# A change to a kernel

A Trainium2 kernel in Tile for eight cores. Each change is traced through the code before it is run; then its result is given, and at the end why.

## The inputs

From the reference program:

~~~python
D_MODEL = 1024
BATCH = 1
SEQ = 512
DEPTH = 2
GRID_W = 64
CTX_LEN = 256
HEAD_DIM = 64
ATTN_DIM = D_MODEL // 2
N_Q_HEADS = ATTN_DIM // HEAD_DIM
N_KV_HEADS = N_Q_HEADS // 4
Q_PER_KV = N_Q_HEADS // N_KV_HEADS
KV_DIM = N_KV_HEADS * HEAD_DIM
GMLP_DIM = D_MODEL - ATTN_DIM
GMLP_GROUP_DIM = 128
N_GMLP_GROUPS = GMLP_DIM // GMLP_GROUP_DIM
CHUNK = 128
MIX_DIM = ATTN_DIM + GMLP_DIM
IN_DIM = ATTN_DIM + 2 * KV_DIM + 2 * GMLP_DIM
FF_DIM = 4 * D_MODEL
Q_BLOCK = 128
ROPE_THETA = 10000.0
EPS = 1e-6
N_MOD = 6
kernel_name = "hybrid_gmlp_gqa_prefix_dit"
_drawn_inputs = setup_float32
def setup_float32(seed: int = 0) -> dict:
    key = jax.random.key(0)
    ks = jax.random.split(key, 17)
    f32 = jnp.float32
    nrm = lambda k, shape, s: (jax.random.normal(k, shape, f32) * s)
    gain = lambda k, shape: 1.0 + 0.02 * jax.random.normal(k, shape, f32)
    return {
        "x": nrm(ks[0], (BATCH, SEQ, D_MODEL), 1.0),
        "c": nrm(ks[1], (BATCH, D_MODEL), 1.0),
        "ctx": nrm(ks[2], (BATCH, CTX_LEN, D_MODEL), 1.0),
        "c_ctx": nrm(ks[3], (D_MODEL,), 1.0),
        "w_mod": nrm(ks[4], (DEPTH, D_MODEL, N_MOD * D_MODEL), D_MODEL ** -0.5),
        "b_mod": nrm(ks[5], (DEPTH, N_MOD * D_MODEL), 0.02),
        "norm1_g": gain(ks[6], (DEPTH, D_MODEL)),
        "w_in": nrm(ks[7], (DEPTH, D_MODEL, IN_DIM), D_MODEL ** -0.5),
        "q_norm_g": gain(ks[8], (DEPTH, HEAD_DIM)),
        "k_norm_g": gain(ks[9], (DEPTH, HEAD_DIM)),
        "gmlp_norm_g": gain(ks[10], (DEPTH, GMLP_DIM)),
        "w_spatial": nrm(ks[11], (DEPTH, N_GMLP_GROUPS, CHUNK, CHUNK), CHUNK ** -0.5),
        "b_spatial": gain(ks[12], (DEPTH, N_GMLP_GROUPS, CHUNK)),
        "w_out": nrm(ks[13], (DEPTH, MIX_DIM, D_MODEL), MIX_DIM ** -0.5),
        "norm2_g": gain(ks[14], (DEPTH, D_MODEL)),
        "w_ff1": nrm(ks[15], (DEPTH, D_MODEL, FF_DIM), D_MODEL ** -0.5),
        "w_ff2": nrm(ks[16], (DEPTH, FF_DIM, D_MODEL), FF_DIM ** -0.5),
    }
def setup_float32(seed=0):
    import zlib
    import numpy as np
    out = dict(_drawn_inputs(seed))
    spreads = {}
    factors = {'ctx': 3.367,
     'norm1_g': 4.145,
     'q_norm_g': 8.0,
     'k_norm_g': 8.0,
     'gmlp_norm_g': 7.095,
     'b_spatial': 7.271,
     'norm2_g': 2.863}
    for name, (base, spread) in spreads.items():
        noise = np.random.default_rng([zlib.crc32(name.encode()), seed]).standard_normal(out[name].shape)
        drawn = base * np.exp(spread * noise) if base else spread * noise
        out[name] = __import__('jax').numpy.asarray(drawn.astype(out[name].dtype))
    for name, factor in factors.items():
        out[name] = (out[name] * factor).astype(out[name].dtype)
    return out
def setup_inputs():
    return {k: jnp.asarray(v).astype(jnp.bfloat16) for k, v in setup_float32(0).items()}
~~~

## The kernel

This version passes the check below.

~~~python
import einops
import numpy as np
import concourse.bass as bass
from concourse import mybir
BF = mybir.dt.bfloat16
F32 = mybir.dt.float32
ACTF = mybir.ActivationFunctionType
ALU = mybir.AluOpType
AX = mybir.AxisListType
ALL = ("core_a", "core_b", "hbm")
GROUPS = [list(range(8))]
EPS = 1e-6
def input_shard_spec():
    return {
        "w_ff1": (None, None, ALL),
        "w_ff2": (None, ALL, None),
        "w_spatial": (None, ("core_a", "core_b"), None, None),
        "b_spatial": (None, ("core_a", "core_b"), None),
        "gmlp_norm_g": (None, ("core_a", "core_b")),
    }
class Dyn:
    def __init__(self, size, **start):
        self.size, self.start = size, start
class Ref:
    def __init__(self, tile, chain, ids, whole=False):
        self.tile, self.chain, self.ids, self.whole = tile, chain, ids, whole
    def _next(self, step, ids, whole=False):
        return Ref(self.tile, self.chain + [step], ids, self.whole or whole)
    def __getitem__(self, key):
        keys = key if isinstance(key, tuple) else (key,)
        whole = False
        plain = []
        for k in keys:
            if isinstance(k, (slice, int)):
                plain.append(k)
            else:
                whole = True
                plain.append(slice(0, k.size))
        dyn = any(isinstance(k, Dyn) for k in keys)
        def step(a, eng):
            if not dyn:
                return a[key]
            return a[tuple(bass.ds(k.start[eng], k.size) if isinstance(k, Dyn) else k for k in keys)]
        return self._next(step, self.ids[tuple(plain)], whole)
    def rearrange(self, pattern, **kw):
        return self._next(lambda a, eng: a.rearrange(pattern, **kw), einops.rearrange(self.ids, pattern, **kw))
    def unsqueeze(self, d):
        return self._next(lambda a, eng: a.unsqueeze(d), np.expand_dims(self.ids, d))
    def broadcast_to(self, shape):
        return self._next(lambda a, eng: a.broadcast_to(shape), np.broadcast_to(self.ids, shape))
    def real(self, eng=None):
        a = self.tile.real()
        for step in self.chain:
            a = step(a, eng)
        return a
    def mask(self):
        t = self.tile
        m = np.zeros(t.free, bool)
        if self.whole:
            m[:] = True
        else:
            m[np.unique(self.ids[0]) % t.free] = True
        first, last = self.ids.reshape(self.ids.shape[0], -1)[[0, -1], 0] // t.free
        return int(first), int(last), m
    @property
    def n(self):
        return int(np.prod(self.ids.shape[1:]))
class Tile:
    def __init__(self, prog, pool, shape, dt, name, tag, bufs):
        self.pool, self.shape, self.dt, self.name, self.tag, self.bufs = pool, shape, dt, name, tag, bufs
        self.psum = pool is prog.psum
        self.free = int(np.prod(shape[1:]))
        self.ap = None
        self.writes, self.reads, self.users = [], [], 0
        self.ids = np.arange(shape[0] * self.free, dtype=np.int32).reshape(shape)
    def __getitem__(self, key):
        return Ref(self, [], self.ids)[key] if key != slice(None) else Ref(self, [lambda a, eng: a[:]], self.ids)
    def real(self):
        if self.ap is None:
            kw = dict(name=self.name)
            if self.tag:
                kw.update(tag=self.tag, bufs=self.bufs)
            self.ap = self.pool.tile(self.shape, self.dt, **kw)
        return self.ap
class Op:
    def __init__(self, eng, emit, dur, lat):
        self.eng, self.emit, self.dur, self.lat = eng, emit, dur, lat
        self.deps, self.outs, self.tiles, self.banks = {}, [], set(), ()
        self.start = self.end = None
        self.xfer = 0.0
        self.load = False
        self.release = 0.0
        self.bias = 0.0
        self.ins = None
class Engine:
    def __init__(self, prog, name, nc_engine):
        self.prog, self.name, self.e = prog, name, nc_engine
    def __getattr__(self, method):
        def call(*args, **kw):
            return self.prog.record({self.name: getattr(self.e, method)}, method, args, kw)
        return call
class Choice:
    def __init__(self, *engines):
        self.engines = engines
    def tensor_copy(self, *args):
        return self.engines[0].prog.record(
            {e.name: e.e.copy if e.name == "ACT" else e.e.tensor_copy for e in self.engines}, "tensor_copy", args, {})
    def tensor_tensor(self, *args):
        return self.engines[0].prog.record({e.name: e.e.tensor_tensor for e in self.engines}, "tensor_tensor", args, {})
class Program:
    def __init__(self, tc, psum):
        self.tc, self.psum, self.ops = tc, psum, []
        self.bias, self.window, self.filler = 0.0, 5, None
    def tile(self, pool, shape, dt, name, tag="", bufs=1):
        return Tile(self, pool, list(shape), dt, name, tag, bufs)
    def touch(self, op, ref, write):
        t = ref.tile
        lo, hi, m = ref.mask()
        op.tiles.add(t)
        for o, l, h, mm in t.writes + (t.reads if write else []):
            if o is not op and l <= hi and lo <= h and (mm & m).any():
                op.deps[o] = True
        (t.writes if write else t.reads).append((op, lo, hi, m))
    def cost(self, eng, method, refs, outs, kw):
        n = max([r.n for r in refs] or [1])
        if method == "dma_start":
            return 0.6
        if eng == "PE":
            return max(0.027, outs[0].n / 1900)
        if eng == "DVE":
            mode = 1.0
            if not any(r.tile.psum for r in refs):
                small = all(r.tile.dt == BF for r in refs)
                if method == "tensor_tensor" and small:
                    mode = 2.0
                if method in ("tensor_copy", "tensor_scalar", "memset"):
                    mode = 4.0 if small else 2.0
            elif method == "tensor_copy" and all(r.tile.dt == BF for r in refs):
                mode = 2.0
            if method == "reciprocal":
                mode = 0.15
            columns = sum(r.n == 1 for r in refs) if method in ("tensor_scalar", "scalar_tensor_tensor") else 0
            return 0.07 + n / 960 / mode + 0.058 * columns
        if eng == "ACT":
            slow = 0.0 if any(r.tile.psum for r in refs if r not in outs) else 0.038
            return 0.055 + n / 1200 + slow + (0.09 if "accum_out" in kw or isinstance(kw.get("scale"), Ref) else 0)
        return 0.03 + n / (1150 if method in ("tensor_copy", "memset") else 390)
    def record(self, engines, method, args, kw):
        refs = [a for a in list(args) + list(kw.values()) if isinstance(a, Ref)]
        outs = [kw["out"]] if "out" in kw else [args[0]]
        outs = [o for o in outs if isinstance(o, Ref)]
        if "accum_out" in kw:
            outs.append(kw["accum_out"])
        reads = [r for r in refs if not any(r is o for o in outs)]
        alts = {e: self.cost(e, method, refs, outs, kw) for e in engines}
        eng = min(alts, key=alts.get)
        def emit():
            real = [a.real(op.eng) if isinstance(a, Ref) else a for a in args]
            rkw = {k: (a.real(op.eng) if isinstance(a, Ref) else a) for k, a in kw.items()}
            return engines[op.eng](*real, **rkw)
        op = Op(eng, emit, alts[eng], 0.2 if eng == "PE" else 0.14)
        op.alts = alts
        if eng == "PE":
            op.cols, op.rows = outs[0].n, args[1].ids.shape[0]
        for r in reads:
            self.touch(op, r, False)
        op.banks = tuple({r.tile for r in reads if r.tile.psum})
        for o in outs:
            self.touch(op, o, True)
            if eng == "PE":
                last = getattr(o.tile, "last_pe", None)
                if last is not None:
                    op.deps[last] = True
                o.tile.last_pe = op
        op.bias = self.bias
        self.ops.append(op)
        return op
    def load(self, engine, out, in_, nbytes, after=None, paced=False, release=0.0):
        op = self.record({engine.name: engine.e.dma_start}, "dma_start", (), dict(out=out, in_=in_))
        op.xfer, op.lat, op.release = nbytes / 360e3, 1.5, release
        if after is not None:
            op.deps[after] = True
            op.after = after
        op.load = paced
        return op
    def exchange(self, emit, dst, src, nbytes):
        op = Op("Pool", emit, 0.1, 1.6)
        op.alts = {"Pool": 0.1}
        op.xfer = nbytes / 360e3
        self.touch(op, src, False)
        self.touch(op, dst, True)
        op.bias = self.bias
        self.ops.append(op)
        return op
    def order(self):
        ops = self.ops
        users = {op: [] for op in ops}
        for op in ops:
            for d in op.deps:
                users[d].append(op)
            for t in op.tiles:
                t.users += 1
        tail = {}
        for op in reversed(ops):
            tail[op] = min(op.alts.values()) + op.xfer + max([op.lat + tail[u] for u in users[op]] or [0])
        left = {op: len(op.deps) for op in ops}
        slots = {}
        free_at = {}
        dma_free = 0.0
        flight = []
        ready = {e: [] for e in ("PE", "DVE", "ACT", "Pool", "SP")}
        avail = {op: op.release for op in ops}
        for op in ops:
            if not left[op]:
                for e in op.alts:
                    ready[e].append(op)
        clock = {e: 0.0 for e in ready}
        done = []
        def slot_time(t):
            if not t.tag or t in slots:
                return 0.0
            f = free_at.setdefault(t.tag, [0.0] * t.bufs)
            return min(f) if f else None
        held = {}
        turns = {}
        columns = {}
        def pe_time(start, op):
            tick = int((start * 1.012 + 9.6) / 3.4133)
            rate = 1200.0
            if columns.get(tick - 1, 0) >= 3060:
                rate = 1950.0 if columns.get(tick - 2, 0) >= 3060 else 2400.0
            columns[tick] = columns.get(tick, 0) + op.cols * op.rows / 128
            return max(0.027, op.cols / rate)
        while any(ready.values()):
            best = None
            for e, lst in ready.items():
                cand = []
                for op in lst:
                    s = max(avail[op], clock[e])
                    for t in op.banks:
                        for x, end in turns.get(t, {}).items():
                            if x != e:
                                s = max(s, end + 0.16)
                    ok = all(s + op.alts[e] <= max(avail[op], clock[x]) + d for x, d in op.alts.items())
                    for t in op.tiles:
                        w = slot_time(t)
                        if w is None:
                            ok = False
                            break
                        s = max(s, w)
                    if ok and op.load and len(flight) >= self.window:
                        s = max(s, flight[-self.window])
                    if ok:
                        cand.append((s, op))
                if not cand:
                    continue
                s0 = min(s for s, _ in cand)
                s, op = max((c for c in cand if c[0] <= s0 + 0.02), key=lambda c: tail[c[1]] + c[1].bias)
                if best is None or s < best[0]:
                    best = (s, op, e)
            assert best is not None, "no instruction can start"
            s, op, op.eng = best
            op.dur = pe_time(s, op) if op.eng == "PE" else op.alts[op.eng]
            for e in op.alts:
                ready[e].remove(op)
            for t in op.tiles:
                if t.tag and t not in slots:
                    f = free_at[t.tag]
                    f.remove(min(f))
                    slots[t] = True
            if op.eng == "PE" and self.filler and clock["PE"] > 2.0:
                while s - clock["PE"] > 0.3:
                    f = Op("PE", self.filler, 0.0, 0.0)
                    f.cols, f.rows, f.start = 512, 128, clock["PE"]
                    f.dur = pe_time(f.start, f)
                    clock["PE"] = f.end = f.start + f.dur
                    done.append(f)
            op.start = s
            clock[op.eng] = s + op.dur
            for t in op.banks:
                turns.setdefault(t, {})[op.eng] = s + op.dur
            end = s + op.dur
            if op.xfer:
                begin = max(dma_free, end + (0.7 if op.eng != "Pool" else 0.1))
                dma_free = begin + op.xfer
                end = dma_free
            fin = end + (op.lat if op.xfer else 0)
            if op.load:
                flight.append(fin)
            op.end = fin
            done.append(op)
            for t in op.tiles:
                t.users -= 1
                t_end = held[t] = max(held.get(t, 0), fin)
                if t.tag and t.users == 0:
                    free_at[t.tag].append(t_end + 0.1)
            for u in users[op]:
                lat = 0.0 if op.xfer else op.lat
                if op.eng == "PE" and "PE" in u.alts:
                    lat = 0.0
                avail[u] = max(avail[u], fin + lat)
                left[u] -= 1
                if not left[u]:
                    for e in u.alts:
                        ready[e].append(u)
        self.done = sorted(done, key=lambda o: o.start)
        return self.done
    def emit(self):
        flight = []
        for op in self.order():
            op.ins = op.emit()
            if getattr(op, "after", None) is not None:
                self.sync(op.ins, op.after.ins)
            if op.load:
                if len(flight) >= self.window:
                    self.sync(op.ins, flight[-self.window])
                flight.append(op.ins)
    def sync(self, later, earlier):
        self.tc.add_manual_dep(
            later.ins, earlier.ins.name,
            mybir.DependencyInfo(mybir.DependencyClass.Sync, mybir.DependencyReason.DATA),
            reason="load window")
def rope_table():
    t = np.arange(512)
    inv = 10000.0 ** (-np.arange(16, dtype=np.float32) / 16)
    pos = np.stack([t // 64, t % 64], axis=1).astype(np.float32)
    ang = pos[:, :, None] * inv[None, None, :]
    cos, sin = np.cos(ang), np.sin(ang)
    c = np.stack([cos, cos], axis=2).reshape(512, 64)
    s = np.stack([-sin, sin], axis=2).reshape(512, 64)
    tab = np.stack([c, s], axis=1).reshape(2, 2, 128, 2, 64)
    both = np.stack([tab, tab[:, ::-1]])
    return np.ascontiguousarray(both.transpose(0, 3, 1, 2, 4, 5)).astype(np.float32)
def kernel(tc, ins, outs):
    nc = tc.nc
    with tc.sbuf_pool(name="const", bufs=1) as cp, tc.sbuf_pool(name="work", bufs=2) as wp, \
            tc.psum_pool(name="psB", bufs=1) as pb:
        body(tc, nc, ins, outs, cp, wp, pb)
def body(tc, nc, ins, outs, cp, wp, pb):
    prog = Program(tc, pb)
    V, S, G, T, SY = (Engine(prog, n, e) for n, e in (
        ("DVE", nc.vector), ("ACT", nc.scalar), ("Pool", nc.gpsimd), ("PE", nc.tensor), ("SP", nc.sync)))
    def ct(name, shape, dt=F32):
        return prog.tile(cp, shape, dt, name)
    def wt(tag, shape, dt=F32, bufs=2):
        return prog.tile(wp, shape, dt, tag, tag, bufs)
    VS, VG = Choice(V, S), Choice(V, G)
    def nbytes(ref):
        return ref.ids.size * (2 if ref.tile.dt == BF else 4)
    def p1(shape, dt=F32):
        return prog.tile(pb, shape, dt, "p1", "p1", 7)
    nc.scalar.preload_act_table_set("natural_log_exp_and_others")
    ctab = nc.inline_tensor(rope_table(), name="rope_tab")
    cc_r = ct("cc_r", [16, 128], BF)
    prog.load(SY, cc_r[0:8], ins["c"][:, :].rearrange("o (k p) -> (o k) p", p=128), 4096)
    prog.load(S, cc_r[8:16], ins["c_ctx"][:].rearrange("(k p) -> k p", p=128), 4096)
    wmod = [prog.tile(cp, [128, 8, 768], BF, "wmod0", "wmod", 1)]
    pid_s = nc.sync.partition_id()
    wm = ins["w_mod"]
    def mod_src(l, col, n):
        return wm[l].rearrange("(k p) n -> p k n", p=128)[:, :, bass.ds(col + pid_s * n, n)]
    prog.load(SY, wmod[0][:, :, 0:256], mod_src(0, 0, 256), nbytes(wmod[0][:, :, 0:256]))
    x_buf = prog.tile(cp, [128, 8, 1024], BF, "x_tok", "wout", 1)
    x_tok = x_buf[0:16, 0:6, :]
    xv = ins["x"][:, :, :].rearrange("o (c s i) d -> (o s) i c d", c=4, s=8, i=16)
    cv = ins["ctx"][:, :, :].rearrange("o (c s i) d -> (o s) i c d", c=2, s=8, i=16)
    prog.load(SY, x_tok[:, 4:6, :], cv[bass.ds(pid_s, 1)].rearrange("o i c d -> (o i) c d"), nbytes(x_tok[:, 4:6, :]))
    prog.load(SY, x_tok[:, 0:4, :], xv[bass.ds(pid_s, 1)].rearrange("o i c d -> (o i) c d"), nbytes(x_tok[:, 0:4, :]))
    jg = pid_s // 2
    jk = pid_s // 4
    pid_v = nc.vector.partition_id()
    hv = (pid_v % 2) * 16
    hw = 16 - hv
    vec = ct("vec", [128, 128], BF)
    prog.load(S, vec[0:96, :], ins["b_mod"][:, :].rearrange("l (a p) -> (l a) p", p=128), nbytes(vec[0:96, :]), release=2.0)
    prog.load(S, vec[96:112, :], ins["norm1_g"][:, :].rearrange("l (a p) -> (l a) p", p=128), nbytes(vec[96:112, :]), release=2.0)
    ident = ct("ident", [128, 128], BF)
    G.memset(ident[:], 1.0)
    G.affine_select(out=ident[:], in_=ident[:], compare_op=ALU.is_equal, fill=0.0, base=0,
                    pattern=[[-1, 128]], channel_multiplier=1)
    ones = ct("ones", [128, 128], BF)
    V.memset(ones[:], 1.0 / 1024)
    zeros = ct("zeros", [128, 512], BF)
    G.memset(zeros[:], 0.0)
    idle = prog.tile(pb, [128, 512], F32, "idle")
    prog.filler = lambda: nc.tensor.matmul(idle[:].real(), ones[:].real(), zeros[:].real(), start=True, stop=True)
    th = ct("th", [128, 16])
    pc = p1([128, 16], BF)
    T.transpose(pc[:], cc_r[:], ident[0:16, 0:16])
    cf = ct("cf", [128, 16])
    V.tensor_copy(cf[:], pc[:])
    V.tensor_scalar(th[:], cf[:], -40.0, None, ALU.max)
    S.activation(th[:], th[:], ACTF.Exp, scale=-1.0)
    S.activation(th[:], th[:], ACTF.Ln, bias=1.0)
    S.activation(th[:], th[:], ACTF.Exp, scale=-1.0)
    sc = ct("sc", [128, 2, 8], BF)
    V.tensor_tensor(sc[:].rearrange("p y k -> p (y k)"), th[:], cf[:], ALU.mult)
    win, win_u, wout = [], [], []
    wi = ins["w_in"]
    def load(dst, src, ev=None):
        prog.load(SY, dst, src, nbytes(dst), ev, paced=True)
    def load_in(l, ev=None):
        w = ct(f"win{l}", [128, 8, 384], BF)
        u = ct(f"wu{l}", [128, 8, 128], BF)
        src = wi[l].rearrange("(k p) n -> p k n", p=128)
        for i, (dst, col, n) in enumerate((
                (w[:, :, 320:384], 512 + jk * 64, 64), (w[:, :, 128:192], 640 + jk * 64, 64),
                (w[:, :, 192:320], jg * 128, 128), (w[:, :, 0:128], 1280 + jg * 128, 128),
                (u[:], 768 + jg * 128, 128))):
            prog.load(SY, dst, src[:, :, bass.ds(col, n)], 2 * nbytes(dst),
                      ev if l or i >= 3 else None, paced=l > 0)
        win.append(w); win_u.append(u)
    def load_out(l, ev=None):
        w = prog.tile(cp, [128, 8, 1024], BF, f"wout{l}", "wout", 1)
        src = ins["w_out"][l].rearrange("(k p) n -> p k n", p=128)
        for h in range(8):
            load(w[:, h:h + 1], src[:, h:h + 1], ev)
        wout.append(w)
    wf1 = [ct(f"wf1_{l}", [128, 8, 512], BF) for l in range(2)]
    wf2 = [ct(f"wf2_{l}", [128, 4, 1024], BF) for l in range(2)]
    def load_f1(l, ev=None):
        a = wf1[l]
        src = ins["w_ff1"][l].rearrange("(k p) n -> p k n", p=128)
        for h in range(4):
            load(a[:, 2 * h:2 * h + 2], src[:, 2 * h:2 * h + 2], ev)
    def load_f2(l, ev=None):
        c = wf2[l]
        src = ins["w_ff2"][l].rearrange("(k p) n -> p k n", p=128)
        for h in range(4):
            load(c[:, h:h + 1], src[:, h:h + 1], ev)
    def load_mod0(ev):
        for h in range(4):
            load(wmod[0][:, 2 * h:2 * h + 2, 256:768], mod_src(0, 2048, 512)[:, 2 * h:2 * h + 2], ev)
    def load_mod1(ev):
        w = prog.tile(cp, [128, 8, 768], BF, "wmod1", "wmod", 1)
        for h in range(4):
            load(w[:, 2 * h:2 * h + 2], mod_src(1, 0, 768)[:, 2 * h:2 * h + 2], ev)
        wmod.append(w)
    pid_a = nc.scalar.partition_id()
    hs = pid_a % 2
    own_other = (Dyn(16, DVE=hv, ACT=hs * 16), Dyn(16, DVE=hw, ACT=16 - hs * 16))
    def small(dst, src, release):
        prog.load(SY, dst, src, nbytes(dst), release=release)
    tab = ct("tab", [128, 2, 2, 2, 64])
    gq = ct("gq", [128, 2, 64], BF)
    gk = ct("gk", [128, 2, 64], BF)
    small(gq[:], ins["q_norm_g"][:, :].unsqueeze(0).broadcast_to([128, 2, 64]), 4.0)
    small(gk[:], ins["k_norm_g"][:, :].unsqueeze(0).broadcast_to([128, 2, 64]), 4.0)
    small(tab[:], ctab[bass.ds(pid_s % 2, 1)].rearrange("o p g s t d -> (o p) g s t d"), 4.0)
    wsp = ct("wsp", [128, 2, 128], BF)
    small(wsp[:], ins["w_spatial"][:, :, :, :].rearrange("l o p q -> p (l o) q"), 10.0)
    bsp = ct("bsp", [128, 2, 128], BF)
    small(bsp[:], ins["b_spatial"][:, :, :].rearrange("l o p -> o l p").broadcast_to([128, 2, 128]), 10.0)
    gng_r = ct("gng_r", [2, 128], BF)
    small(gng_r[:], ins["gmlp_norm_g"][:, :], 10.0)
    vec2 = ct("vec2", [16, 128], BF)
    small(vec2[:], ins["norm2_g"][:, :].rearrange("l (a p) -> (l a) p", p=128), 10.0)
    RM = [ct("RM0a", [128, 8, 4]), ct("RM0b", [128, 8, 8]), ct("RM1", [128, 8, 12])]
    H = [[[ct(f"H{b}_{g}_{q}", [128, 8, 128], BF) for q in range(2)] for g in range(3)] for b in range(2)]
    RX = [[ct(f"RX{l}_{g}", [128, 8, 32], BF) for g in range(3 if l == 0 else 2)] for l in range(2)]
    RF = [[ct(f"RF_{g}_{q}", [128, 8, 128], BF) for q in range(2)] for g in range(3)]
    shared = [t[:].real() for t in RM + sum(H[0] + H[1] + RF, []) + RX[0] + RX[1] + [wf1[0], wf2[0]]]
    with tc.collective(replica_groups=GROUPS, shared_outs=shared, sems=48) as cc:
        sems = iter(cc.sems)
        def send(dst, src, **kw):
            s = next(sems)
            def emit():
                d = dst.real()
                ins = cc.remote_dma_broadcast_einops(d, src.real(), remote_sem=s, **kw)
                cc.wait_inc(s, ins, acquire=[d])
            prog.exchange(emit, dst, src, nbytes(dst))
        def ag(dst, src):
            send(dst, src, repeat="R p f -> S p R f")
        def a2a(dst, src):
            send(dst, src, rearrange="R p S f -> S p R f")
        vecT = ct("vecT", [128, 128])
        gng = ct("gng", [128, 2])
        M = [ct(f"M{l}", [128, 6, 8, 2]) for l in range(2)]
        A = [ct(f"A{l}", [128, 2, 8, 2]) for l in range(2)]
        def mod_send(l, b0, b1, rm):
            n = b1 - b0
            ps = p1([128, n, 2])
            for b in range(n):
                for k in range(8):
                    T.matmul(ps[:, b, :], wmod[l][:, k, (b0 + b) * 128:(b0 + b + 1) * 128], sc[:, :, k], start=(k == 0), stop=(k == 7))
            mp = ct(f"mp{l}_{b0}", [128, 2 * n])
            ev = VS.tensor_copy(mp[:], ps[:].rearrange("p b y -> p (b y)"))
            ag(rm[:], mp[:])
            return ev
        def mod_recv(l, f0, f1, rm, norms):
            m = M[l]
            m2 = m[:].rearrange("p a k y -> p (a k) y")[:, f0:f1]
            V.tensor_tensor(m2, rm[:].rearrange("p r (b y) -> p (r b) y", y=2), vecT[:, l * 48 + f0:l * 48 + f1].unsqueeze(2).broadcast_to([128, f1 - f0, 2]), ALU.add)
            for n in norms:
                gcol = vecT[:, 96 + n * 16 + l * 8:96 + n * 16 + l * 8 + 8]
                V.scalar_tensor_tensor(A[l][:, n], m[:, 1 + 3 * n], 1.0, gcol.unsqueeze(2).broadcast_to([128, 8, 2]), ALU.add, ALU.mult)
        load_in(0, mod_send(0, 0, 2, RM[0]))
        X = [ct(f"X{g}", [128, 8, 32]) for g in range(3)]
        for g in (2, 0, 1):
            px = p1([128, 8, 32], BF)
            for k in range(8):
                for e in range(2):
                    T.transpose(px[:, k, e * 16:e * 16 + 16], x_tok[:, 2 * g + e, k * 128:(k + 1) * 128], ident[0:16, 0:16])
            VS.tensor_copy(X[g][:], px[:])
        pv = p1([128, 112], BF)
        T.transpose(pv[:], vec[0:112, :], ident[0:112, 0:112])
        VS.tensor_copy(vecT[:, 0:112], pv[:])
        def bk(a):
            return a.unsqueeze(2).broadcast_to(list(a.ids.shape) + [32])
        def ln_exp(dst, src, scale):
            S.activation(dst, src, ACTF.Ln, bias=EPS, scale=scale)
            S.activation(dst, dst, ACTF.Exp, scale=-0.5)
        def rstd_of(g):
            sq = wt("sq", [128, 8, 32], BF)
            S.activation(sq[:], X[g][:], ACTF.Square)
            ss = p1([128, 32])
            for k in range(8):
                T.matmul(ss[:], ones[:], sq[:, k, :], start=(k == 0), stop=(k == 7))
            rs = wt("rs", [128, 32], bufs=3)
            ln_exp(rs[:], ss[:], 1.0)
            return rs
        def norm_send(l, n, g, hb, scaled=None):
            y = 1 if g == 2 else 0
            rs = None if scaled else rstd_of(g)
            t = wt("nt", [128, 8, 32])
            if scaled is None:
                VG.tensor_tensor(t[:], X[g][:], bk(A[l][:, n, :, y]), ALU.mult)
            for q in range(2):
                k = slice(4 * q, 4 * q + 4)
                if scaled is None:
                    VG.tensor_tensor(t[:, k], t[:, k], rs[:].unsqueeze(1).broadcast_to([128, 4, 32]), ALU.mult)
                else:
                    VG.tensor_tensor(t[:, k], scaled[:, k], bk(A[l][:, n, k, y]), ALU.mult)
                hs_ = wt("hsend", [128, 4, 32], BF, bufs=4)
                ev = VG.tensor_tensor(hs_[:], t[:, k], bk(M[l][:, 3 * n, k, y]), ALU.add)
                ag(H[hb][g][q][:], hs_[:].rearrange("p k t -> p (k t)"))
            return ev
        TC, TS = [], []
        def tables(l):
            tcl = ct(f"TC{l}", [128, 3, 4, 64])
            tsl = ct(f"TS{l}", [128, 2, 4, 64])
            gs = wt("gains", [128, 2, 64])
            gw = wt("gains_sw", [128, 2, 64])
            V.tensor_scalar(gs[:, 0], gq[:, l], 0.125, None, ALU.mult)
            V.tensor_copy(gs[:, 1], gk[:, l])
            a, b = (t[:].rearrange("p e (a b f) -> p (e a) b f", a=2, b=2) for t in (gs, gw))
            for h in range(2):
                VG.tensor_copy(b[:, :, h], a[:, :, 1 - h])
            for e in range(2):
                VG.tensor_copy(tcl[:, 2, 2 * e:2 * e + 2], gs[:, e].unsqueeze(1).broadcast_to([128, 2, 64]))
            for dst, gg, t in ((tcl, gs, 0), (tsl, gw, 1)):
                for e in range(2):
                    src = tab[:, :, :, t] if e else tab[:, :, 0, t].unsqueeze(2).broadcast_to([128, 2, 2, 64])
                    G.tensor_tensor(dst[:, 0:2, 2 * e:2 * e + 2], src,
                                    gg[:, e].unsqueeze(1).unsqueeze(1).broadcast_to([128, 2, 2, 64]), ALU.mult)
            TC.append(tcl); TS.append(tsl)
        wsT = ct("wsT", [128, 2, 128], BF)
        def late_consts():
            for ll in range(2):
                pw = p1([128, 128], BF)
                T.transpose(pw[:], wsp[:, ll, :], ident[:])
                VS.tensor_copy(wsT[:, ll, :], pw[:])
            pg = p1([128, 2], BF)
            T.transpose(pg[:], gng_r[:], ident[0:2, 0:2])
            VS.tensor_copy(gng[:], pg[:])
            pg = p1([128, 16], BF)
            T.transpose(pg[:], vec2[:], ident[0:16, 0:16])
            VS.tensor_copy(vecT[:, 112:128], pg[:])
        cidx = {2: 0, 0: 2, 1: 4}
        kT, Vt, qT = [], [], []
        for l in range(2):
            k_ = ct(f"kT{l}", [65, 6, 128], BF)
            v_ = ct(f"V{l}", [128, 6, 65], BF)
            G.memset(k_[64:65], 1.0)
            G.memset(v_[:, :, 64:65], 1.0)
            kT.append(k_); Vt.append(v_)
            qT.append(ct(f"qT{l}", [65, 3, 2, 128], BF))
        MS = [[ct(f"MS{l}_{g}", [128, 8, 2, 16], BF) for g in range(3 if l == 0 else 2)] for l in range(2)]
        HPs = {}
        def repack(l, g):
            HP = wt("HP", [128, 2, 8, 128], BF, bufs=3)
            for q in range(2):
                Hg = H[0][g][q][:].rearrange("p r (k t) -> p r k t", k=4)
                for e, off in enumerate(own_other):
                    ev = VS.tensor_copy(HP[:, e, 4 * q:4 * q + 4].rearrange("p k (r t) -> p r k t", r=8), Hg[:, :, :, off])
            HPs[l, g] = HP
            return ev
        def qkv(l, g, hasq):
            HP, w = HPs[l, g], win[l]
            pz = p1([128, 6, 64])
            for e in range(2):
                for k in range(8):
                    if e == 0:
                        if hasq:
                            o, r = pz[:, 1:5], w[:, k, 128:384].rearrange("p (b d) -> p b d", d=64)
                        else:
                            o, r = pz[:, 1:5:3], w[:, k, 128:384].rearrange("p (b d) -> p b d", d=64)[:, 0:4:3]
                    else:
                        o, r = pz[:, 0:6:5], w[:, k, 128:384].rearrange("p (b d) -> p b d", d=64)[:, 0:4:3]
                    T.matmul(o, HP[:, e, k, :], r, start=(k == 0), stop=(k == 7))
            q0 = 0 if hasq else 2
            z = wt("z", [128, 4, 64])
            rs = wt("rsk", [128, 4])
            junk = wt("junk", [128, 64], BF)
            VS.tensor_copy(z[:, q0:], pz[:, 2 + q0:])
            for e in range(q0, 4):
                S.activation(junk[:], z[:, e], ACTF.Square, accum_out=rs[:, e:e + 1])
            ln_exp(rs[:, q0:], rs[:, q0:], 1.0 / 64)
            VS.tensor_copy(Vt[l][:, cidx[g]:cidx[g] + 2, 0:64], pz[:, 0:2])
            t1 = wt("t1", [128, 4, 64])
            V.tensor_tensor(t1[:, q0:], z[:, q0:], TC[l][:, g, q0:], ALU.mult)
            if g != 2:
                t2 = wt("t2", [128, 4, 64])
                zz = z[:, q0:].rearrange("p e (a b f) -> p (e a) b f", a=2, b=2)
                to = t2[:, q0:].rearrange("p e (a b f) -> p (e a) b f", a=2, b=2)
                tt = TS[l][:, g, q0:].rearrange("p e (a b f) -> p (e a) b f", a=2, b=2)
                for b in range(2):
                    VG.tensor_tensor(to[:, :, b], zz[:, :, 1 - b], tt[:, :, b], ALU.mult)
                VG.tensor_tensor(t1[:, q0:], t1[:, q0:], t2[:, q0:], ALU.add)
            qk = wt("qk", [128, 4, 64], BF)
            V.tensor_tensor(qk[:, q0:], t1[:, q0:], rs[:, q0:].unsqueeze(2).broadcast_to([128, 4 - q0, 64]), ALU.mult)
            pt = p1([64, 2, 128], BF)
            for e in (2, 3):
                T.transpose(pt[:, 3 - e, :], qk[:, e, :], ident[:])
            VS.tensor_copy(kT[l][0:64, cidx[g]:cidx[g] + 2, :], pt[:])
            if hasq:
                pt = p1([64, 2, 128], BF)
                for e in range(2):
                    T.transpose(pt[:, e, :], qk[:, e, :], ident[:])
                VS.tensor_copy(qT[l][0:64, g], pt[:])
        def gmlp(l, g):
            HP = HPs[l, g]
            pgu = p1([128, 256])
            for k in range(8):
                T.matmul(pgu[:, 0:128], HP[:, 0, k, :], win[l][:, k, 0:128], start=(k == 0), stop=(k == 7))
            for k in range(8):
                T.matmul(pgu[:, 128:256], win_u[l][:, k, :], HP[:, 0, k, :], start=(k == 0), stop=(k == 7))
            sg = wt("sg", [128, 256])
            S.activation(sg[:], pgu[:], ACTF.Square)
            V.scalar_tensor_tensor(sg[:], sg[:], 1.0 / 0.044715, pgu[:], ALU.add, ALU.mult)
            V.tensor_scalar(sg[:], sg[:], -590.0, None, ALU.max)
            S.activation(sg[:], sg[:], ACTF.Exp, scale=-2.0 * 0.7978845608028654 * 0.044715)
            S.activation(sg[:], sg[:], ACTF.Ln, bias=1.0)
            S.activation(sg[:], sg[:], ACTF.Exp, scale=-1.0)
            gu = wt("gu", [128, 2, 128])
            V.tensor_tensor(gu[:].rearrange("p a f -> p (a f)"), sg[:], pgu[:], ALU.mult)
            st = wt("st", [128, 6])
            V.bn_stats(st[:], gu[:, 0])
            mv = wt("mv", [128, 2])
            V.bn_aggr(mv[:], st[:])
            ln_exp(mv[:, 1:2], mv[:, 1:2], 1.0)
            gn = wt("gn", [128, 128], BF)
            V.tensor_scalar(gn[:], gu[:, 0], mv[:, 0:1], mv[:, 1:2], ALU.subtract, ALU.mult)
            pm = p1([128, 128])
            T.matmul(pm[:], gn[:], wsT[:, l, :], start=True, stop=True)
            tm = wt("tm", [128, 128])
            V.scalar_tensor_tensor(tm[:], pm[:], gng[:, l:l + 1], bsp[:, l, :], ALU.mult, ALU.add)
            VG.tensor_tensor(MS[l][g][:, :, 1, :], tm[:].rearrange("p (s i) -> p s i", s=8), gu[:, 1].rearrange("p (s i) -> p s i", s=8), ALU.mult)
        def attn_max(l, g):
            nk = 2 if g == 2 else 6
            nb = (nk + 2) // 3
            mx = wt("mx", [128, 2, 2], BF)
            for hd in range(2):
                for b in range(nb):
                    n = min(3, nk - 3 * b)
                    ps = p1([128, n * 128])
                    T.matmul(ps[:], qT[l][0:64, g, hd, :], kT[l][0:64, 3 * b:3 * b + n, :].rearrange("p c t -> p (c t)"), start=True, stop=True)
                    V.tensor_reduce(mx[:, b, hd:hd + 1], ps[:], AX.X, ALU.max, negate=True)
            if nb == 2:
                V.tensor_tensor(mx[:, 0], mx[:, 0], mx[:, 1], ALU.min)
            pr = p1([65, 2, 128], BF)
            for hd in range(2):
                T.transpose(pr[64:65, hd, :], mx[:, 0, hd:hd + 1], ident[:])
            VS.tensor_copy(qT[l][64:65, g], pr[64:65])
        def attn_out(l, g):
            nk = 2 if g == 2 else 6
            PT = wt("PT", [128, 6, 2, 128], BF)
            for b in range(0, nk, 2):
                ps = p1([128, 2, 256])
                for c in range(2):
                    T.matmul(ps[:, c, :], kT[l][:, b + c, :], qT[l][:, g].rearrange("p h t -> p (h t)"), start=True, stop=True)
                S.activation(PT[:, b:b + 2].rearrange("p c h t -> p (c h t)"), ps[:].rearrange("p c t -> p (c t)"), ACTF.Exp)
            po = p1([128, 2, 65])
            for hd in range(2):
                for c in range(nk):
                    T.matmul(po[:, hd, :], PT[:, c, hd, :], Vt[l][:, c, :], start=(c == 0), stop=(c == nk - 1))
            sm = wt("sm", [128, 2])
            V.reciprocal(sm[:], po[:, :, 64])
            o = wt("o", [128, 2, 64], BF)
            V.tensor_tensor(o[:], po[:, :, 0:64], sm[:].unsqueeze(2).broadcast_to([128, 2, 64]), ALU.mult)
            pot = p1([128, 128], BF)
            T.transpose(pot[:], o[:].rearrange("p h d -> p (h d)"), ident[:])
            VS.tensor_copy(MS[l][g][:, :, 0, :], pot[:].rearrange("p (s i) -> p s i", s=8))
        def mix_send(l, g):
            a2a(RX[l][g][:], MS[l][g][:].rearrange("p s t i -> p s (t i)"))
        def outproj(l, g):
            y = 1 if g == 2 else 0
            rx = RX[l][g][:].rearrange("p (j h) (t i) -> p j t h i", h=2, t=2)
            py = p1([128, 8, 32])
            for n in range(8):
                for kt in range(8):
                    T.matmul(py[:, n, :], wout[l][:, kt, n * 128:(n + 1) * 128], rx[:, kt % 4, kt // 4], start=(kt == 0), stop=(kt == 7))
            t = wt("yt", [128, 8, 32])
            V.tensor_tensor(t[:], py[:], bk(M[l][:, 2, :, y]), ALU.mult)
            V.tensor_tensor(X[g][:], X[g][:], t[:], ALU.add)
            return norm_send(l, 1, g, 1)
        def ff(l, g):
            y = 1 if g == 2 else 0
            Hg = [H[1][g][q][:].rearrange("p r (k t) -> p r k t", k=4) for q in range(2)]
            h1 = wt("h1", [128, 4, 256], BF)
            for mp in range(2):
                pf = p1([128, 2, 256])
                for mi in range(2):
                    m = 2 * mp + mi
                    for k in range(8):
                        T.matmul(pf[:, mi, :], wf1[l][:, k, m * 128:(m + 1) * 128], Hg[k // 4][:, :, k % 4, :], start=(k == 0), stop=(k == 7))
                rl = wt("rl", [128, 2, 256], BF)
                S.activation(rl[:], pf[:], ACTF.Relu)
                V.tensor_tensor(h1[:, 2 * mp:2 * mp + 2], rl[:], rl[:], ALU.mult)
            for np_ in range(4):
                if np_ % 2 == 0:
                    FS = wt("FS", [128, 8, 4, 32], BF, bufs=4)
                for ni in range(2):
                    n = np_ * 2 + ni
                    pf = p1([128, 256])
                    for k in range(4):
                        T.matmul(pf[:], wf2[l][:, k, n * 128:(n + 1) * 128], h1[:, k, :], start=(k == 0), stop=(k == 3))
                    o = FS[:, :, np_ % 2 * 2 + ni, :]
                    i = pf[:].rearrange("p (s t) -> p s t", s=8)
                    gate = M[l][:, 5, n, y:y + 1]
                    if np_ % 2 == ni:
                        S.activation(o, i, ACTF.Copy, scale=gate)
                    else:
                        V.tensor_scalar(o, i, gate, None, ALU.mult)
                if np_ % 2:
                    a2a(RF[g][np_ // 2][:], FS[:].rearrange("p s n t -> p s (n t)"))
        def ff_sum(g, q):
            pr = p1([128, 4, 32])
            for r in range(8):
                T.matmul(pr[:].rearrange("p n t -> p (n t)"), ident[:], RF[g][q][:, r, :], start=(r == 0), stop=(r == 7))
            return pr
        def next_norm(l, g):
            for q in range(2):
                k = slice(4 * q, 4 * q + 4)
                V.tensor_tensor(X[g][:, k], X[g][:, k], ff_sum(g, q)[:], ALU.add)
            norm_send(l + 1, 0, g, 0)
        RO = (wf1[0][0:64], wf2[0][0:64].rearrange("p a (b f) -> p (a b) f", b=2))
        def finish(l, g):
            ov = outs[0][:, :, :].rearrange("o (c s i) (q f) -> o c q i s f", c=4, s=8, i=16, q=2)
            px = p1([64, 4, 128], BF)
            xo = wt("xo", [64, 512], BF, bufs=1)
            for q in range(2):
                r = slice(q * 32, q * 32 + 32)
                xb = wt("xb", [128, 4, 32], BF)
                V.tensor_tensor(xb[:], X[g][:, 4 * q:4 * q + 4], ff_sum(g, q)[:], ALU.add)
                for k in range(4):
                    T.transpose(px[r, k, :], xb[:, k, :], ident[:])
                VS.tensor_copy(xo[r], px[r].rearrange("p a f -> p (a f)"))
                ag(RO[g][r], xo[r])
                for e in range(2):
                    prog.load(SY if e else S, ov[0, 2 * g + e, q], RO[g][q * 32 + e * 16:q * 32 + (e + 1) * 16], 131072)
        def rank(stage, l, g):
            prog.bias = BIAS.get(f"{stage}{l}{g}", 0.0)
        BIAS = dict(q00=10.0, t00=10.0, g00=10.0, o00=-16.0, f00=-16.0, n00=-16.0, q01=14.0, t01=14.0, g01=14.0, o01=78.0, f01=78.0, n01=78.0, q02=13.0, t02=13.0, g02=13.0, o02=-18.0, f02=-18.0, n02=-18.0, q10=-68.0, t10=-68.0, g10=-68.0, o10=34.0, f10=34.0, n10=34.0, q11=-135.0, t11=-135.0, g11=-135.0, o11=-190.0, f11=-190.0, n11=-190.0, q12=130.0)
        mod_recv(0, 0, 16, RM[0], [0])
        scaled = {}
        for g in (2, 0, 1):
            scaled[g] = wt(("t1", "t2", "yt")[g], [128, 8, 32])
            VG.tensor_tensor(scaled[g][:], X[g][:], rstd_of(g)[:].unsqueeze(1).broadcast_to([128, 8, 32]), ALU.mult)
        for g in (2, 0, 1):
            norm_send(0, 0, g, 0, scaled[g])
        tables(0)
        late_consts()
        def mix(l, g):
            rank("t", l, g)
            attn_max(l, g)
            attn_out(l, g)
            rank("g", l, g)
            gmlp(l, g)
            mix_send(l, g)
        for g in (2, 0, 1):
            rank("q", 0, g)
            ev = repack(0, g)
            qkv(0, g, True)
            if g == 2:
                mix(0, 2)
        prog.bias = 0.0
        load_mod0(ev)
        load_out(0, ev); load_f1(0, ev); load_f2(0, ev)
        mod_send(0, 2, 6, RM[1])
        for g in (0, 1):
            mix(0, g)
        prog.bias = 0.0
        mod_recv(0, 16, 48, RM[1], [1])
        for g in (2, 0, 1):
            rank("o", 0, g)
            ev = outproj(0, g)
        prog.bias = 0.0
        load_mod1(ev); load_in(1, ev); load_f1(1, ev); load_f2(1, ev); load_out(1, ev)
        tables(1)
        for g in (2, 0, 1):
            rank("f", 0, g)
            ff(0, g)
        prog.bias = 0.0
        mod_send(1, 0, 6, RM[2])
        mod_recv(1, 0, 48, RM[2], [0, 1])
        for g in (2, 0, 1):
            rank("n", 0, g)
            next_norm(0, g)
            rank("q", 1, g)
            repack(1, g)
            qkv(1, g, g != 2)
        for g in (0, 1):
            mix(1, g)
        for g in (0, 1):
            rank("o", 1, g)
            outproj(1, g)
        for g in (0, 1):
            rank("f", 1, g)
            ff(1, g)
        for g in (0, 1):
            rank("n", 1, g)
            finish(1, g)
        with tc.manual_schedule():
            prog.emit()
~~~

## The check

Each version is built for the chip and then run in the instruction-level simulator with its race detector on. The run must end, and the outputs must be finite and agree with the reference within bounds. A version can fail by a data race, a semaphore race, a deadlock, NaN or inf, wrong values, a read of memory that it has not written, or a refusal by the build. The simulator fills memory that was never written with NaN and refuses most reads of bytes that still belong to an earlier tile. Tile gives a tile its slot at its first write; tiles of one tag take their slots in the order in which the code first writes them, while other ready work may be reordered; a deadlock over slots is found when the kernel is built. The race detector takes semaphore waits and drains, with what follows from them, as order. Queue order serves between TensorE's matmuls and transposes, except in the row-tile case below; on another engine it does not order a compute instruction's write after an earlier compute instruction's read, whatever the distance. It also counts as data races, when nothing orders them, two engines on one PSUM bank and 32-partition quadrant, reads included; two matmuls from different row tiles of one tiling mode into one bank and quadrant; and two Pool instructions in which different Q7 cores both read or both write the same 16 partitions, the cores being counted from each operand's start partition. A wait on an engine's compute instruction covers its earlier compute instructions. Most reads of SBUF or PSUM bytes last written under another tensor's name are refused, padding included.

## Change 1, to the kernel above

~~~diff
--- before.py
+++ after.py
@@ -162,6 +162,7 @@
         op.alts = alts
         if eng == "PE":
             op.cols, op.rows = outs[0].n, args[1].ids.shape[0]
+            op.head = outs[0].tile.last_pe.head if kw.get("start") is False else op
         for r in reads:
             self.touch(op, r, False)
         op.banks = tuple({r.tile for r in reads if r.tile.psum})
@@ -203,6 +204,9 @@
         tail = {}
         for op in reversed(ops):
             tail[op] = min(op.alts.values()) + op.xfer + max([op.lat + tail[u] for u in users[op]] or [0])
+        for op in ops:
+            if op.eng == "PE" and op.head is not op:
+                tail[op] = max(tail[op], tail[op.head] + 0.01)
         left = {op: len(op.deps) for op in ops}
         slots = {}
         free_at = {}
@@ -704,19 +708,20 @@
             V.tensor_tensor(t[:], py[:], bk(M[l][:, 2, :, y]), ALU.mult)
             V.tensor_tensor(X[g][:], X[g][:], t[:], ALU.add)
             return norm_send(l, 1, g, 1)
+        def pieces(l, g):
+            return ((0, 4), (4, 6), (6, 8)) if (l, g) == (1, 1) else ((0, 4), (4, 8))
+        def part(t, a, b, w=32, rows=slice(0, 128)):
+            flat = t[rows].rearrange("p r f -> p (r f)") if len(t.shape) == 3 else t[rows].rearrange("p r n t -> p (r n t)")
+            return flat[:, a % 4 * 8 * w:a % 4 * 8 * w + (b - a) * 8 * w].rearrange("p (r f) -> p r f", r=8)
         def ff(l, g):
             y = 1 if g == 2 else 0
             Hg = [H[1][g][q][:].rearrange("p r (k t) -> p r k t", k=4) for q in range(2)]
             h1 = wt("h1", [128, 4, 256], BF)
-            for mp in range(2):
-                pf = p1([128, 2, 256])
-                for mi in range(2):
-                    m = 2 * mp + mi
-                    for k in range(8):
-                        T.matmul(pf[:, mi, :], wf1[l][:, k, m * 128:(m + 1) * 128], Hg[k // 4][:, :, k % 4, :], start=(k == 0), stop=(k == 7))
-                rl = wt("rl", [128, 2, 256], BF)
-                S.activation(rl[:], pf[:], ACTF.Relu)
-                V.tensor_tensor(h1[:, 2 * mp:2 * mp + 2], rl[:], rl[:], ALU.mult)
+            for m in range(4):
+                pf = p1([128, 256])
+                for k in range(8):
+                    T.matmul(pf[:], wf1[l][:, k, m * 128:(m + 1) * 128], Hg[k // 4][:, :, k % 4, :], start=(k == 0), stop=(k == 7))
+                V.scalar_tensor_tensor(h1[:, m], pf[:], 0.0, pf[:], ALU.max, ALU.mult)
             for np_ in range(4):
                 if np_ % 2 == 0:
                     FS = wt("FS", [128, 8, 4, 32], BF, bufs=4)
@@ -725,40 +730,49 @@
                     pf = p1([128, 256])
                     for k in range(4):
                         T.matmul(pf[:], wf2[l][:, k, n * 128:(n + 1) * 128], h1[:, k, :], start=(k == 0), stop=(k == 3))
-                    o = FS[:, :, np_ % 2 * 2 + ni, :]
+                    a, b = next(p for p in pieces(l, g) if p[0] <= n < p[1])
+                    o = part(FS, a, b).rearrange("p s (n t) -> p s n t", t=32)[:, :, n - a, :]
                     i = pf[:].rearrange("p (s t) -> p s t", s=8)
                     gate = M[l][:, 5, n, y:y + 1]
                     if np_ % 2 == ni:
                         S.activation(o, i, ACTF.Copy, scale=gate)
                     else:
                         V.tensor_scalar(o, i, gate, None, ALU.mult)
-                if np_ % 2:
-                    a2a(RF[g][np_ // 2][:], FS[:].rearrange("p s n t -> p s (n t)"))
-        def ff_sum(g, q):
-            pr = p1([128, 4, 32])
+                for a, b in pieces(l, g):
+                    if b == 2 * np_ + 2:
+                        a2a(part(RF[g][a // 4], a, b), part(FS, a, b))
+        def ff_sum(g, a, b):
+            pr = p1([128, b - a, 32])
+            src = part(RF[g][a // 4], a, b)
             for r in range(8):
-                T.matmul(pr[:].rearrange("p n t -> p (n t)"), ident[:], RF[g][q][:, r, :], start=(r == 0), stop=(r == 7))
+                T.matmul(pr[:].rearrange("p n t -> p (n t)"), ident[:], src[:, r, :], start=(r == 0), stop=(r == 7))
             return pr
         def next_norm(l, g):
-            for q in range(2):
-                k = slice(4 * q, 4 * q + 4)
-                V.tensor_tensor(X[g][:, k], X[g][:, k], ff_sum(g, q)[:], ALU.add)
+            for a, b in pieces(l, g):
+                V.tensor_tensor(X[g][:, a:b], X[g][:, a:b], ff_sum(g, a, b)[:], ALU.add)
             norm_send(l + 1, 0, g, 0)
-        RO = (wf1[0][0:64], wf2[0][0:64].rearrange("p a (b f) -> p (a b) f", b=2))
+        def room(g, a, b, r):
+            t = (wf1, wf2)[g][0]
+            flat = t[r].rearrange("p a f -> p (a f)")
+            return flat[:, a % 4 * 1024:a % 4 * 1024 + (b - a) * 1024].rearrange("p (r f) -> p r f", r=8)
         def finish(l, g):
-            ov = outs[0][:, :, :].rearrange("o (c s i) (q f) -> o c q i s f", c=4, s=8, i=16, q=2)
-            px = p1([64, 4, 128], BF)
+            ov = outs[0][:, :, :].rearrange("o (c s i) f -> o c i s f", c=4, s=8, i=16)
             xo = wt("xo", [64, 512], BF, bufs=1)
-            for q in range(2):
+            for a, b in pieces(l, g):
+                q = a // 4
                 r = slice(q * 32, q * 32 + 32)
+                n = b - a
                 xb = wt("xb", [128, 4, 32], BF)
-                V.tensor_tensor(xb[:], X[g][:, 4 * q:4 * q + 4], ff_sum(g, q)[:], ALU.add)
-                for k in range(4):
+                V.tensor_tensor(xb[:, 0:n], X[g][:, a:b], ff_sum(g, a, b)[:], ALU.add)
+                px = p1([64, n, 128], BF)
+                for k in range(n):
                     T.transpose(px[r, k, :], xb[:, k, :], ident[:])
-                VS.tensor_copy(xo[r], px[r].rearrange("p a f -> p (a f)"))
-                ag(RO[g][r], xo[r])
+                piece = xo[r, a % 4 * 128:a % 4 * 128 + n * 128]
+                VS.tensor_copy(piece, px[r].rearrange("p a f -> p (a f)"))
+                ag(room(g, a, b, r), piece)
                 for e in range(2):
-                    prog.load(SY if e else S, ov[0, 2 * g + e, q], RO[g][q * 32 + e * 16:q * 32 + (e + 1) * 16], 131072)
+                    prog.load(SY if e else S, ov[0, 2 * g + e, :, :, a * 128:b * 128],
+                              room(g, a, b, slice(q * 32 + e * 16, q * 32 + (e + 1) * 16)), 32768 * n)
         def rank(stage, l, g):
             prog.bias = BIAS.get(f"{stage}{l}{g}", 0.0)
         BIAS = dict(q00=10.0, t00=10.0, g00=10.0, o00=-16.0, f00=-16.0, n00=-16.0, q01=14.0, t01=14.0, g01=14.0, o01=78.0, f01=78.0, n01=78.0, q02=13.0, t02=13.0, g02=13.0, o02=-18.0, f02=-18.0, n02=-18.0, q10=-68.0, t10=-68.0, g10=-68.0, o10=34.0, f10=34.0, n10=34.0, q11=-135.0, t11=-135.0, g11=-135.0, o11=-190.0, f11=-190.0, n11=-190.0, q12=130.0)
~~~

### Trace

1. The hunks, in the diff's order.
   - `record`: each PE op gains `op.head`.
   - `order`: the `tail` of continuing matmuls is raised.
   - `pieces` and `part`: they choose the feature split and slice RF and FS flat.
   - `ff`, first half: four `[128, 256]` PSUM tiles of tag `p1`, and one DVE instruction that replaces the ScalarE Relu and the square.
   - `ff`, second half: FS written through `part`, and sends per piece.
   - `ff_sum` and `next_norm`: sums per piece.
   - `room` and `finish`: per-piece `px`, `xo` columns, gather into `wf1[0]`/`wf2[0]`, and output DMAs.

2. Can `outs[0].tile.last_pe.head` be missing? It is read only where `start` is False. In each accumulation loop k=0 has `start=True`, so that op gets `head = op`, and the later loop sets `o.tile.last_pe = op`. At k=1 the attribute exists, and at k=7 the head is still the k=0 op. Transposes carry no `start` and become their own head. Fillers are built directly as `Op` and never enter `prog.ops`. This closes.

3. Can the raised `tail` reorder matmuls of one bank? `op.deps[last] = True` chains all PE ops on a tile, and `left[op]` keeps an op out of `ready` until its predecessor is done. The tail only ranks ready ops. In `pgu`, the second group's start therefore still follows the first group's k=7. The Trainium skill's PSUM page says a second `first_mm` clears the bank's bits, and here the first group has already finished. This closes.

4. Slots of `p1`, 7 banks plus `idle`. A new `pf` is `[128, 256]` fp32, 1 KiB, padded to one bank. One that starts on `Hg[0]` may hold its bank until `Hg[1]` arrives. Both halves come from one `norm_send`, where `rstd_of` precedes both sends, so the second half needs no further `p1` tile on this core. In `finish`, `px` used to span both q and now lives for one piece. No new hold-and-wait cycle appears.

5. `part`, by hand. RF is `[128, 8, 128]`, FS is `[128, 8, 4, 32]`; both flatten to 1024 columns.
   - (0,4): columns 0:1024, viewed `[128, 8, 128]`.
   - (4,8): `4 % 4 = 0`, again 0:1024.
   - (4,6): 0:512, viewed `[128, 8, 64]`.
   - (6,8): `6 % 4 = 2`, 512:1024, viewed `[128, 8, 64]`.

   The two short pieces are disjoint. For n=7, a=6, the write goes to index 1 of two. FS is renewed at np_=0 and np_=2, so n=4..7 share one tile.

6. Is every piece sent after its last write? `b == 2 * np_ + 2` gives b=4 at np_=1, b=6 at np_=2 and b=8 at np_=3. Each comes after both `ni` trips. Group (1,1) sends three pieces and the others two. The source and destination shapes match, `[128, 8, 64]` or `[128, 8, 128]`, with unit steps within a row. This closes.

7. Semaphores: `sems=48`, one per send. The older count is mod 3, first norms 6, mix 5, outproj 10, ff 10, next norms 6 and finish 4, which makes 44. The change adds one in `ff(1, 1)` and one in `finish(1, 1)`: 46. `next(sems)` does not run out, and no semaphore is shared.

8. `ff_sum` reads `src[:, r, :]` of the same `part` view that the send fills, and `pr` has `(b - a) * 32` columns, equal to 64 or 128. RF is reused in layer 1. A peer's layer-1 `ff` for g needs this core's `H[1][g]`, which follows `X[g]` and thus this core's layer-0 `ff_sum`. That order closes the overwrite.

9. `room` and `finish`. A weight tile flattens to 4096 columns. (0,4) takes 0:4096 with f=512, (4,6) takes 0:2048 with f=256, and (6,8) takes 2048:4096. `piece` is `[32, n*128]`, so the gathered view `[32, 8, n*128]` agrees. The output slice is `[16, 8, n*128]`, and so is the source of rows `q*32 + e*16` onward. Its bytes are 16·8·n·128·2 = 32768n, as passed. Transposes go to partitions 0 or 32, and only those rows of `px` are read. `xb[:, 0:n]` is written before its n transposes. This closes.

10. The new DVE line is `V.scalar_tensor_tensor(h1[:, m], pf[:], 0.0, pf[:], ALU.max, ALU.mult)`. Where do its operands live? `pf = p1([128, 256])`, and `p1` builds from `pb`, the PSUM pool. Argument two is a PSUM tensor, and argument four is the same PSUM tensor, a stream rather than a pointer scalar, with 256 elements per partition. The removed code read PSUM only once, in `S.activation(rl[:], pf[:], ACTF.Relu)`, and multiplied `rl` by `rl` from SBUF.

11. Is that pair legal? The Trainium skill's PSUM page states that a VectorE instruction may take at most one tensor input from PSUM, and that a second one is read as zeros with no error. Its exceptions are pointer scalars and two match pairs, neither of which applies. Other lines with `pgu`, `pm`, `po` or `py` pair one PSUM tensor with SBUF operands. This is the only line with two.

12. Followed through, for m=0: the first operand gives max(pf, 0), and the second is read as zeros, so `h1[:, 0]` is 0. The same happens for m=1, 2 and 3, in every call of `ff`, in both layers. The second feed-forward matmuls then produce 0, the gates multiply 0, and `RF` carries zeros. `X[g]` loses its whole feed-forward term. With unit-scale weights that term is a large part of the output. The result is finite, with no NaN.

13. The alternative is that the rule is enforced as a refusal, or that the simulator reads both streams. The printed lines show neither; the page speaks of silence. Addresses, piece bounds, semaphores and slots all close. The one fault is certain on every schedule: two PSUM tensor inputs in one VectorE instruction, forecast as finite wrong values. Should it be read as intended, the riskiest remaining access is the split `RF` write, closed by step 5's disjoint columns.

Verdict before the run: it gives wrong values (chance of passing: 33 in 100).

### Result

The version was refused by the build.

~~~text
AssertionError: scalar_tensor_tensor: in0 and in1 cannot both be in PSUM; an instruction reads at most one non-scalar input from PSUM (copy one to SBUF first)
~~~

## Trying a fix

Steps 10 and 11 found it: in `ff`, `scalar_tensor_tensor` takes `pf[:]` as in0 and in1, both PSUM; the build refuses. No other line does. A repair needs one PSUM read; ScalarE's Relu into `h1[:, m]`, squared there, keeps the four tiles and needs no `rl`.

~~~diff
--- before.py
+++ after.py
@@ -722,5 +722,6 @@
                 for k in range(8):
                     T.matmul(pf[:], wf1[l][:, k, m * 128:(m + 1) * 128], Hg[k // 4][:, :, k % 4, :], start=(k == 0), stop=(k == 7))
-                V.scalar_tensor_tensor(h1[:, m], pf[:], 0.0, pf[:], ALU.max, ALU.mult)
+                S.activation(h1[:, m], pf[:], ACTF.Relu)
+                V.tensor_tensor(h1[:, m], h1[:, m], h1[:, m], ALU.mult)
             for np_ in range(4):
                 if np_ % 2 == 0:
~~~

Only ScalarE now reads `pf`; the square has both inputs in SBUF, in the same partitions. `record` makes the square depend on the Relu, and the second matmuls on the square. The bf16 rounding equals the original's. No tag or slot is added. The in-place multiply overlaps exactly, as other lines do. What remains is a fault hidden behind the refusal, most likely in the split sends or `room`; the trace's counts, 46 of 48 semaphores and disjoint columns, speak against one. Chance of passing: 86 in 100.

The patched version passed the check.

The patched version passes, so the build accepts the Relu and the square, and the run met no second fault; it was not run on a chip. The patch cures the fault and adds no order beyond the square's need of the Relu. It gives up the single DVE instruction per tile. The four PSUM tiles, the pieces, `room` and the raised `tail` stay; no run tested any of them alone.

## Why change 1 failed

The case turns on one rule: a VectorE instruction takes at most one non-scalar input from PSUM. The Trainium skill's PSUM page gives it for the engine, and the builder asserts it as the instruction is issued, in `prog.emit()`, before any value exists. Using one tile twice does not make it one input. Before the change ScalarE's Relu was the only read of these `pf` tiles, and the square took `rl` from SBUF.

On a chip. The build refuses this version, so no program exists and nothing reaches a chip.

The trace in hindsight. Step 12 followed the operand pair to zeros in `h1`, and step 13 said of a refusal that "The printed lines show neither". Both forecasts, and the verdict of wrong values, were false: no value was computed. What the page says of the chip, that it reports no error, was taken to hold for the builder too. The check lists "a refusal by the build" among the failures, and both operands are visibly tiles of `prog.psum`, so a static rule on operand memory could be met when the instruction is built, ahead of any value. That made a refusal by the build the failure to rank ahead of wrong values. No line of the printed code shows the assertion itself.

Step 7's count holds: 3 for the modulation and 6 + 5 + 10 + 10 + 6 + 4 give 44, and 46 after the change, under `sems=48`. The patched version passed with it.

Step 12's claim about the size of the lost term was tested by no run, and its "unit-scale weights" do not match the inputs, which scale `w_ff1` by `D_MODEL ** -0.5` and `w_ff2` by `FF_DIM ** -0.5`.

To carry over. When a change fuses or rewrites a VectorE instruction, check the memory of every non-scalar input: two from PSUM break the skill's limit, and this builder refuses `scalar_tensor_tensor` with in0 and in1 both there, even when they are the same tile.
